# A change to a kernel

A Trainium2 kernel in raw Bass. Each change is traced through the code before it is run; then its result is given, and at the end why.

## The inputs

From the reference program:

~~~python
D_MODEL = 1024
BATCH = 1
SEQ = 512
DEPTH = 2
DEC_BATCH = 8
DEC_SEQ = 1
PAST_LEN = 1024
PAGE_SIZE = 128
N_MIXERS = 2
N_SWA_LAYERS = (DEPTH + 1) // 2
N_SSM_LAYERS = DEPTH // 2
HEAD_DIM = 64
N_HEADS = D_MODEL // HEAD_DIM
N_KV_HEADS = 4
GQA_GROUP = N_HEADS // N_KV_HEADS
WINDOW = 128
ATTN_BLOCK = WINDOW
CACHE_WIN = min(WINDOW, PAST_LEN)
PROMPT_WIN = min(WINDOW, SEQ)
SSM_GROUP = 16
N_SSM_GROUPS = D_MODEL // SSM_GROUP
SSM_STATE = 64
D_FF = 2816
CONV_W = 3
RMS_EPS = 1e-6
DT_MIN = 1e-3
DT_MAX = 1e-1
kernel_name = "swa_sink_s5_convffn_hybrid_step"
F32 = jnp.float32
~~~

The reference program's inputs, by name, type and shape:

~~~text
x_prompt: float32 [1, 512, 1024]
x_sample: float32 [8, 1, 1024]
cache_k: float32 [1, 8, 128, 4, 64]
cache_v: float32 [1, 8, 128, 4, 64]
state_ssm_re: float32 [1, 8, 64, 64]
state_ssm_im: float32 [1, 8, 64, 64]
state_conv: float32 [2, 8, 2, 5632]
norm_mix: float32 [2, 1024]
norm_ffn: float32 [2, 1024]
w_qkv: float32 [1, 1024, 1536]
w_o: float32 [1, 1024, 1024]
q_norm: float32 [1, 64]
k_norm: float32 [1, 64]
sinks: float32 [1, 16]
ssm_a_re: float32 [1, 64, 64]
ssm_a_im: float32 [1, 64, 64]
ssm_log_dt: float32 [1, 64]
ssm_b_re: float32 [1, 64, 64, 16]
ssm_b_im: float32 [1, 64, 64, 16]
ssm_c_re: float32 [1, 64, 16, 64]
ssm_c_im: float32 [1, 64, 16, 64]
ssm_d: float32 [1, 1024]
w_glu: float32 [1, 1024, 2048]
w_up: float32 [2, 1024, 5632]
conv_w: float32 [2, 3, 5632]
conv_b: float32 [2, 5632]
w_down: float32 [2, 2816, 1024]
~~~

## The kernel

This version passes the check below. Parts that the changes do not touch are left out, as marked.

~~~python
import math
from contextlib import ExitStack
import concourse.bass as bass
from concourse import mybir
ALU = mybir.AluOpType
ACT = mybir.ActivationFunctionType
AX = mybir.AxisListType
F32 = mybir.dt.float32
F32R = mybir.dt.float32r
BF16 = mybir.dt.bfloat16
P = 128
D, SEQ, NS = 1024, 512, 8
TOK = SEQ + NS
HALF = TOK // 2
KT = D // P
FF, F2 = 2816, 5632
NPAIR = FF // P // 2
HEADS, HD, KVH = 16, 64, 4
NB = SEQ // P
GROUPS, GC, ST = 64, 16, 64
CH = 8
NC = SEQ // CH
GP = GROUPS // 2
JQ = 4
NJ = GP // JQ
# ... lines 26 to 37 left out
BASE, _u = {}, 0
for _s in STAGES:
    BASE[_s[0]] = _u
# ... lines 41 to 51 left out
def trunk_program(nc, i, o):
    with ExitStack() as ctx:
        sems = {}
        def sem(name):
            if name not in sems:
                sems[name] = ctx.enter_context(nc.semaphore(name))
            return sems[name]
        cur = [(nc.sbuf_base + 63) // 64 * 64]
        def place(name, cols, dt=F32, at=None):
            size = (cols * (2 if dt == BF16 else 4) + 31) // 32 * 32
            off = cur[0] if at is None else at
            if at is None:
                cur[0] += size
            t = nc.alloc_sbuf_tensor_at(name, [P, cols], dt, offset=off)
            return t, off
        x, _ = place("x", KT * TOK)
# ... lines 68 to 72 left out
        hx_hi, HX = place("hx_hi", KT * TOK, F32R)
        hx_lo, _ = place("hx_lo", KT * TOK, F32R)
        hid_hi, D0 = place("hid_hi", NPAIR * TOK, F32R)
        hid_lo, _ = place("hid_lo", NPAIR * TOK, F32R)
        op_hi, _ = place("op_hi", KT * TOK, F32R, at=D0)
        op_lo, _ = place("op_lo", KT * TOK, F32R, at=D0 + 4 * KT * TOK)
# ... lines 79 to 84 stand in the diff
        vc, _ = place("vc", NS * 256, at=D1 + 48 * TOK + 4096)
        kc, _ = place("kc", NS * 256, at=D0 + 8 * KT * TOK)
        new_rows, _ = place("new_rows", 512, at=D0 + 8 * KT * TOK + 8192)
        probs = [place(f"probs{b}", NB * 256, at=HX + 4096 * b)[0] for b in range(2)]
        probsT = [place(f"probsT{b}", 7 * P, at=HX + 8192 + 3584 * b)[0] for b in range(2)]
        ksT, _ = place("ksT", NS * 2 * P, at=HX + 15360)
        s_st, _ = place("s_st", P, at=HX + 23552)
        s_pr, _ = place("s_pr", P, at=HX + 24064)
        s_pT, _ = place("s_pT", P, at=HX + 24576)
        qk_rms = [place(f"qk_rms{b}", TOK, at=HX + 25088 + 2112 * b)[0] for b in range(2)]
        up_row = [place(f"up_row{b}", UCOL, at=D1 + 2112 * b)[0] for b in range(2)]
        conv = [place(f"conv{b}", TOK, at=D1 + 4224 + 2112 * b)[0] for b in range(2)]
        silu_g, _ = place("silu_g", TOK, at=D1 + 8448)
        hid, _ = place("hid", TOK, at=D1 + 10560)
        toep, _ = place("toep", CH * GROUPS * GC, at=D0)
# ... lines 100 to 110 stand in the diff
        ident16, _ = place("ident16", P, BF16)
# ... lines 112 to 118 stand in the diff
        nsink_row, _ = place("nsink_row", 1)
        eps, _ = place("eps", 1)
        soft, _ = place("soft", 2 * 16)
        s_soft, _ = place("s_soft", 8)
        sq = [place(f"sq{b}", TOK)[0] for b in range(2)]
        sqs, _ = place("sqs", TOK)
        rstd, _ = place("rstd", TOK)
        cw, _ = place("cw", 44 * 3)
        cb, _ = place("cb", 44)
        cbuf, _ = place("cbuf", 2 * 44 * NS)
        pre, _ = place("pre", 44 * NS)
        crow, _ = place("crow", 44 * 10)
        h0, _ = place("h0", 2 * GP * NS)
        ah0, _ = place("ah0", 2 * GP * NS)
        x_fin, _ = place("x_fin", 2 * GP)
        mag8, _ = place("mag8", GP)
        rec, REC = place("rec", JQ * 2 * P)
        ptmp, _ = place("ptmp", 2 * JQ * 64)
        bb, BB = place("bb", 2 * GP * GC)
# ... lines 138 to 144 stand in the diff
        prm, _ = place("prm", 16 * GP, at=D0 + 8192)
        braw, _ = place("braw", 2 * GP * GC, at=D0)
        btmp, _ = place("btmp", 2 * GP * GC, at=D0 + 4096)
        assert cur[0] <= nc.sbuf_usable_end, (cur[0], nc.sbuf_usable_end)
        ps = ctx.enter_context(nc.psum_tensor("ps", [P, 8, 512], F32))
        def scratch(name, shape):
            return nc.dram_tensor(name, shape, F32).ap()
        g_scr = scratch("g_scr", (NJ, P, JQ * 2 * P))
# ... lines 153 to 161 stand in the diff
            return ps[:, 2 * u:2 * u + 2, 0:HALF]
        misc = [ps[:, 4:6, 0:HALF], ps[:, 6:8, 0:HALF]]
        w_in = [sem("w_in0"), sem("w_in1")]
        hi_done, lo_done = sem("w_hi_done"), sem("w_lo_done")
        units_done, evac = sem("units_done"), sem("evac")
        sq_done, sqs_done = sem("sq_done"), sem("sqs_done")
        hx_hi_done, hx_ready = sem("hx_hi_done"), sem("hx_ready")
        stat_done, sd_done, rstd_done = sem("stat_done"), sem("sd_done"), sem("rstd_done")
        op_ready, hid_ready = sem("op_ready"), sem("hid_ready")
        consts_in, x_in, prm_in, cache_in, conv_in = (sem(n) for n in (
# ... lines 172 to 174 left out
        crow_done, crow_out = sem("crow_done"), sem("crow_out")
        out_done = sem("out_done")
        n_out = [0]
        def loop(eng, n, first, body):
            for k in range(first):
# ... lines 180 to 185 stand in the diff
            def load_unit(stage, n):
                name, w, row, _, kt = INFO[stage]
                for b in range(2):
                    u = BASE[stage] + 2 * n + b
                    sp.wait_ge(lo_done, u + 1)
                    src = i[w][bass.ds(row + 2 * n + b, 1)].rearrange("o p c -> (o p) c")
                    sp.dma_start(w_raw[b][:, 0:kt * P], src).then_inc(w_in[b], 16)
            def load_stage(stage, first=0):
                with sp.Fori(first, INFO[stage][3] // 2) as n:
                    load_unit(stage, n)
            def store(dst, src):
# ... lines 197 to 203 stand in the diff
                sp.dma_start(sink_row[n * HEADS:(n + 1) * HEADS, :], i["sink_col"]).then_inc(consts_in, 16)
            sp.dma_start(x[:].rearrange("p (k t) -> p k t", k=KT),
# ... lines 206 to 209 left out
            for e in range(2):
                sp.dma_start(prm[64 * e:64 * e + 64, 2 * GP:3 * GP],
                             i["log_dt"][e:e + 1, :].to_broadcast([64, GP])).then_inc(prm_in, 16)
            for n, name in enumerate(("b_re", "b_im")):
                sp.dma_start(braw[:, n * GP * GC:(n + 1) * GP * GC], i[name]).then_inc(prm_in, 16)
            for n, name in enumerate(("c_re", "c_im")):
                sp.dma_start(cc[:, n * GP * GC:(n + 1) * GP * GC], i[name]).then_inc(prm_in, 16)
            for n, name in enumerate(("h0_re", "h0_im")):
                sp.dma_start(h0[:, n * GP * NS:(n + 1) * GP * NS], i[name]).then_inc(prm_in, 16)
            for t, name in ((cw, "conv_w"), (cb, "conv_b"), (cbuf, "conv_buf")):
                sp.dma_start(t[:], i[name][0]).then_inc(conv_in, 16)
# ... lines 221 to 235 left out
            store(o["k_prompt"], tiles(qkvT, 8, 2).rearrange("p (k t) -> p k t", k=2)[:, :, SEQ - P:SEQ])
            store(o["v_prompt"], tiles(qkvT, 10, 2).rearrange("p (k t) -> p k t", k=2)[:, :, SEQ - P:SEQ])
# ... lines 238 to 280 stand in the diff
                else:
# ... lines 282 to 303 stand in the diff
            for m in range(KT):
                sp.wait_ge(evac, BASE["dn11"] + m + 3)
                store(o["yT"][m * P:(m + 1) * P, :], tiles(x, m))
            sp.wait_ge(out_done, n_out[0])
        @block.gpsimd
        def _(pool):
            pl = sem("pool_step")
            done = [0]
            def after(ins, j=None):
                done[0] += 1
                ins.then_inc(pl, 1)
                pool.wait_ge(pl, done[0] if j is None else j * per[0] + done[0])
            per = [0]
            def pre_rows():
                w3 = cw[:].rearrange("p (t j) -> p t j", j=3)
                c3 = cbuf[:].rearrange("p (r t n) -> p r t n", r=2, n=NS)
                p3 = pre[:].rearrange("p (t n) -> p t n", n=NS)
                for r, out in ((0, c3[:, 0]), (1, p3)):
                    after(pool.tensor_tensor(out, c3[:, r], w3[:, :, r:r + 1].to_broadcast([P, 44, NS]),
                                             ALU.mult))
                after(pool.tensor_tensor(p3, p3, c3[:, 0], ALU.add))
                pool.sem_inc(sem("pre_done"), 1)
# ... lines 326 to 347 left out
            def tables(j):
# ... lines 349 to 374 left out
                pool.dma_start(c_scr[bass.ds(j, 1)].rearrange("o p c -> (o p) c"), rec[:]).then_inc(scr, 16)
# ... lines 376 to 384 left out
                pool.dma_start(e_scr[bass.ds(j, 1)].rearrange("o p c -> (o p) c"),
                               rec[:, 0:2 * JQ * NC]).then_inc(scr, 16)
                pool.wait_ge(scr, 48 * j + 48)
                assert done[0] - start == per[0], done[0] - start
            scr = sem("scr_out")
            per[0] = 2 * 4 + 6 * (3 + 1 + 3 + 6)
# ... lines 391 to 411 stand in the diff
                t0 = ptmp[:, 0:JQ * 64].rearrange("p (q c) -> p q c", q=JQ)
                t1 = ptmp[:, JQ * 64:JQ * 128].rearrange("p (q c) -> p q c", q=JQ)
# ... lines 414 to 418 left out
                after(tt(out[:, :, 0, :], t0, t1, ALU.subtract))
                tt(t0, z[:, 1], e[:, 0], ALU.mult)
# ... lines 421 to 429 stand in the diff
                act.wait_ge(w_in[b], 8 * (u - b) + 16)
                act.wait_ge(units_done, u + 1)
                act.activation(w_hi[b][:, 0:kt * P], w_raw[b][:, 0:kt * P], ACT.Copy).then_inc(hi_done, 1)
            def norm_in(n, k, b, slots=2):
                if not (n == 0 and isinstance(k, int) and k < 2):
                    act.wait_ge(sqs_done, n * KT + k + 1 - slots)
                act.activation(sq[b][:], tiles(x, k), ACT.Square).then_inc(sq_done, 1)
# ... lines 437 to 442 stand in the diff
            def stage(name, work, last_k=None):
                n = INFO[name][3] // 2
                kt = INFO[name][4]
                nxt = ORDER.index(name) + 1
                k_next = STAGES[nxt][4] if nxt < len(STAGES) else None
                def body(it, k):
                    for b in range(2):
                        u = BASE[name] + 2 * it + b
                        if k:
                            split(u + 2, b, k)
                        if name in NORM_OF and isinstance(it, int) and it == 0 and b == 0:
                            norm_sd(NORM_OF[name])
                        work(it, b, u)
                first = 1 if name[:2] == "up" or name == "qkv" else 0
                for it in range(first):
                    body(it, kt)
# ... lines 459 to 465 stand in the diff
            split(0, 0, KT)
            split(1, 1, KT)
# ... lines 468 to 475 left out
            for t in range(10):
                act.wait_ge(evac, BASE["qkv"] + t + 3)
                if t >= 2:
                    act.wait_ge(sem("qk_stat"), t - 1)
                act.activation(sq[t % 2][:], tiles(qkvT, t), ACT.Square).then_inc(sem("qk_sq"), 1)
# ... lines 481 to 542 left out
            def residual(n):
                def work(it, b, u):
                    act.wait_ge(evac, u + 3)
                    norm_in(n, 2 * it + b, b)
                return work
            def ffn(layer, half):
# ... lines 549 to 553 left out
                def up(it, b, u):
# ... lines 555 to 560 left out
                    act.activation(conv[b][:], up_row[b][:, 2:UCOL], ACT.Identity,
                                   scale=cw[:, bass.ds(t * 3 + 2, 1)],
                                   bias=cb[:, bass.ds(t, 1)]).then_inc(conv_first, 1)
                    if b == 0:
# ... lines 565 to 569 left out
                        act.activation(silu_g[:], conv[0][:], ACT.Silu).then_inc(silu_done, 1)
                if layer == 0 and half == 0:
                    act.wait_ge(sem("attn_stored"), 1)
                if layer == 1 and half == 0:
                    act.wait_ge(crow_out, 1)
                    act.wait_ge(conv_in, 96)
# ... lines 576 to 581 left out
            norm_sd(2)
            for j in range(NJ):
# ... lines 584 to 615 stand in the diff
            ffn(1, 0)
            ffn(1, 1)
        @block.vector
        def _(dve):
            dv = sem("dve_step")
            done = [0]
            def after(ins):
                done[0] += 1
                ins.then_inc(dv, 1)
                dve.wait_ge(dv, done[0])
            def split(u, b, kt):
                dve.wait_ge(hi_done, u + 1)
                dve.tensor_tensor(w_lo[b][:, 0:kt * P], w_raw[b][:, 0:kt * P],
                                  w_hi[b][:, 0:kt * P].bitcast(F32), ALU.subtract).then_inc(lo_done, 1)
            def norm_in(n, k, b, first=False):
                dve.wait_ge(sq_done, n * KT + k + 1)
                if first:
                    dve.tensor_copy(sqs[:], sq[b][:]).then_inc(sqs_done, 1)
                else:
                    dve.wait_ge(sqs_done, n * KT + k)
                    dve.tensor_tensor(sqs[:], sqs[:], sq[b][:], ALU.add).then_inc(sqs_done, 1)
# ... lines 637 to 641 left out
            def norm_rstd(n):
                dve.wait_ge(sd_done, n + 1)
                dve.reciprocal(rstd[:], sq[0][:]).then_inc(rstd_done, 1)
                dve.wait_ge(rstd_done, n + 1)
            def stage(name, take, work=None):
                n = INFO[name][3] // 2
                kt = INFO[name][4]
                nxt = ORDER.index(name) + 1
                k_next = STAGES[nxt][4] if nxt < len(STAGES) else None
                def body(it, k):
                    for b in range(2):
                        u = BASE[name] + 2 * it + b
                        waits_norm = name in NORM_OF and isinstance(it, int) and it == 0 and b == 0
                        if waits_norm:
                            split(u + 2, b, k)
                            norm_rstd(NORM_OF[name])
                        if take:
                            take(it, b, u)
                        if k and not waits_norm:
                            split(u + 2, b, k)
                        if work:
                            work(it, b, u)
                first = 1 if name[:2] == "up" or name == "qkv" or name in PREPARES else 0
                for it in range(first):
                    body(it, kt)
                with dve.Fori(first, n - 1) as it:
                    body(it, kt)
                body(n - 1, k_next)
            dve.memset(eps[:], EPS)
# ... lines 671 to 677 stand in the diff
                norm_in(0, k, k % 2, k == 0)
            split(0, 0, KT)
# ... lines 680 to 682 left out
            tt, ts, stt = dve.tensor_tensor, dve.tensor_scalar, dve.scalar_tensor_tensor
# ... lines 684 to 816 left out
            def residual(name, n=None):
                def take(it, b, u):
                    m = 2 * it + b
                    dve.wait_ge(units_done, u + 3)
                    tt(halves(tiles(x, m)), acc(b), halves(tiles(x, m)), ALU.add).then_inc(evac, 1)
                def work(it, b, u):
                    if n is not None:
                        dve.wait_ge(evac, u + 3)
                        norm_in(n, 2 * it + b, b, isinstance(it, int) and it == 0 and b == 0)
                stage(name, take, work)
            def ffn(layer, half):
# ... lines 828 to 847 left out
                def work(it, b, u):
# ... lines 849 to 853 left out
                    stt(c[:, 0:SEQ], up_row[b][:, 0:SEQ], cw[:, bass.ds(t * 3, 1)], c[:, 0:SEQ],
                        ALU.mult, ALU.add).then_inc(conv_part, 1)
                    tt(c[:, SEQ:TOK], c[:, SEQ:TOK], pre[:, bass.ds(t * NS, NS)], ALU.add)
                    dve.wait_ge(conv_part, n + 1)
                    stt(c[:, 0:SEQ], up_row[b][:, 1:1 + SEQ], cw[:, bass.ds(t * 3 + 1, 1)], c[:, 0:SEQ],
                        ALU.mult, ALU.add).then_inc(conv_done, 1)
# ... lines 860 to 862 left out
                    else:
                        dve.wait_ge(silu_done, hb + it + 1)
                        dve.wait_ge(conv_done, n + 1)
                        if not (hb == 0 and isinstance(it, int) and it == 0):
                            dve.wait_ge(hid_ready, hb + it)
                        tt(hid[:], silu_g[:], c[:], ALU.mult).then_inc(hid_prod, 1)
                stage(f"up{layer}{half}", take, work)
                hid_lo_of(NPAIR - 1)
                residual(f"dn{layer}{half}", 2 if (layer, half) == (0, 1) else None)
# ... lines 872 to 890 stand in the diff
                v = [ps[:, 2 * b + ri, 0:288].rearrange("p (q c) -> p q c", q=JQ) for ri in range(2)]
                e = rots[b][:].rearrange("p (r q c) -> p r q c", r=2, q=JQ)
# ... lines 893 to 905 left out
                ins.then_inc(sem("v_used"), 1)
                if j >= 2:
                    dve.wait_ge(sem("x_done"), j - 1)
                for ri in range(2):
                    for q in range(JQ):
                        at = (ri * JQ + q) * NC
                        ins = dve.tensor_tensor_scan(
                            zst[b][:, at:at + NC],
                            mag8[:, JQ * j + q:JQ * j + q + 1].to_broadcast([P, NC]),
# ... lines 915 to 940 stand in the diff
            ffn(1, 0)
            ffn(1, 1)
        @block.tensor
        def _(pe):
            def unit(stage, n, b, hi, lo, kwait=None):
# ... lines 946 to 948 left out
                pe.wait_ge(evac, u + 1)
                for k in range(kt):
# ... lines 951 to 953 left out
                    for h in range(2):
                        c0 = k * TOK + h * HALF
# ... lines 956 to 960 left out
                ins.then_inc(units_done, 1)
# ... lines 962 to 967 left out
            def stage(name, hi, lo, ready):
                unit(name, 0, 0, hi, lo, ready)
                if name in NORM_OF:
                    norm_stat(NORM_OF[name])
                unit(name, 0, 1, hi, lo)
                with pe.Fori(1, INFO[name][3] // 2) as n:
# ... lines 974 to 980 stand in the diff
                if t >= 2:
                    pe.wait_ge(sem("qk_sd"), t - 1)
                elif t == 0:
                    pe.wait_ge(sd_done, 1)
# ... lines 985 to 991 left out
            pe.wait_ge(evac, BASE["wo"] + 2)
# ... lines 993 to 1014 left out
            for n in range(NS):
                for p in range(2):
                    for e in range(2):
                        r = slice(64 * e, 64 * e + 64)
                        c0 = n * 8 + p * 4
# ... lines 1020 to 1031 left out
            for n in range(NS):
                for p in range(2):
                    for e in range(2):
                        c0 = n * HEADS + p * 8 + e * 4
# ... lines 1036 to 1061 left out
            def turn(a):
# ... lines 1063 to 1069 left out
                for blk in range(NB):
                    for prev in ((0,) if blk == 0 else (1, 0)):
                        slot = 2 * blk - prev
                        c0 = blk * 256 + (0 if prev else P)
# ... lines 1074 to 1099 left out
            pe.wait_ge(op_ready, 9)
# ... lines 1101 to 1103 left out
            stage("up01", hx_hi, hx_lo, None)
            stage("dn01", hid_hi, hid_lo, (hid_ready, NPAIR))
# ... lines 1106 to 1131 stand in the diff
                        for e in range(2):
                            g = 2 * gp + e
                            c0 = (gp * 2 + ri) * P + 64 * e
# ... lines 1135 to 1138 left out
            def outputs(j):
                pe.wait_ge(sem(f"c_in{j % 2}"), 16 * (j // 2 + 1))
                pe.wait_ge(sem("x_done"), j + 1)
                if j == 0:
                    pe.wait_ge(sem("toep_in"), 16 * CH)
                    pe.wait_ge(sem("x_seeded"), 1)
                    pe.wait_ge(sem("rsb_done"), 1)
                if j >= 2:
                    pe.wait_ge(sem("yc_done"), j - 1)
                c5 = recs[j % 2][:].rearrange("p (q r n) -> p q r n", q=JQ, r=2)
                t3 = toep[:].rearrange("p (m g) -> p m g", g=GROUPS)
                for q in range(JQ):
                    gp = JQ * j + q
                    for e in range(2):
# ... lines 1153 to 1156 left out
                        for ri in range(2):
                            c0 = (gp * 2 + ri) * XW
                            ins = pe.matmul(out, c5[r, q, ri, :], xst[r, c0:c0 + 72], start=False,
                                            stop=(ri == 1))
# ... lines 1161 to 1173 stand in the diff
            stage("dn11", hid_hi, hid_lo, (hid_ready, 3 * NPAIR))
def kernel(**inputs):
# ... lines 1176 to 1198 left out
    prev, same = np.where(c > r, 0.0, off), np.where(c <= r, 0.0, off)
    d["masks"] = np.concatenate([off, same, prev, same, prev, same, prev, same], 1).astype(b16)
# ... lines 1201 to 1207 stand in the diff
    d["cache_v"] = a["cache_v"][0].reshape(NS, P, KVH * HD)
    d["a_re"] = a["ssm_a_re"][0].reshape(GP, P).T
# ... lines 1210 to 1222 left out
    arrays, ins, res = {}, {}, {}
# ... lines 1224 to 1226 left out
        ins[name] = nc.dram_tensor(f"in_{name}", v.shape, _mybir.dt.from_np(v.dtype), kind="ExternalInput").ap()
# ... lines 1228 to 1243 left out
~~~

## The check

Each version is built for the chip and then run in the instruction-level simulator with its race detector on. The run must end, and the outputs must be finite and agree with the reference within bounds. A version can fail by a data race, a semaphore race, a deadlock, NaN or inf, wrong values, a read of memory that it has not written, or a refusal by the build. The simulator fills memory that was never written with NaN and refuses most reads of bytes that still belong to an earlier tile. The race detector takes semaphore waits and drains, with what follows from them, as order. Queue order serves between TensorE's matmuls and transposes, except in the row-tile case below; on another engine it does not order a compute instruction's write after an earlier compute instruction's read, whatever the distance. It also counts as data races, when nothing orders them, two engines on one PSUM bank and 32-partition quadrant, reads included; two matmuls from different row tiles of one tiling mode into one bank and quadrant; and two Pool instructions in which different Q7 cores both read or both write the same 16 partitions, the cores being counted from each operand's start partition. A wait on an engine's compute instruction covers its earlier compute instructions. Most reads of SBUF or PSUM bytes last written under another tensor's name are refused, padding included.

## Change 1, to the kernel above

~~~diff
--- before.py
+++ after.py
@@ -79,6 +79,7 @@
         D1 = cur[0]
         XW = NC + NS + 1
         UW = NC + 2 * NS
+        YW = NC + NS
         cur[0] += 4 * (GROUPS * UW + 2 * GP * XW)
         qkvT, _ = place("qkvT", 12 * TOK, at=D1)
         vtok, _ = place("vtok", NB * 256, at=D1 + 48 * TOK)
@@ -100,11 +101,15 @@
         recs = [place(f"recs{b}", JQ * 2 * P, at=D0 + 32768 + 4096 * b)[0] for b in range(2)]
         rots = [place(f"rots{b}", 2 * JQ * NC, at=D0 + 40960 + 2048 * b)[0] for b in range(2)]
         wst, _ = place("wst", GP * 2 * P, at=HX)
-        yc, _ = place("yc", GROUPS * (NC + NS), at=HX)
+        yc = [place(f"yc{b}", CH * YW, at=HX + 4 * CH * YW * b)[0] for b in range(2)]
+        z_raw, _ = place("z_raw", KT * TOK, at=HX + 8 * CH * YW)
         u_in, _ = place("u_in", GROUPS * UW, at=D1)
         xst, _ = place("xst", GP * 2 * XW, at=D1 + 4 * GROUPS * UW)
-        h_ssm, _ = place("h_ssm", KT * TOK, at=D1 + 4 * GROUPS * UW)
-        y_in, _ = place("y_in", KT * TOK, at=D1)
+        hg, _ = place("hg", KT * TOK, at=D1 + 4 * GROUPS * UW)
+        z_hi, _ = place("z_hi", KT * TOK, F32R, at=D1)
+        z_lo, _ = place("z_lo", KT * TOK, F32R, at=D1 + 4 * GROUPS * UW)
+        glu_in = [place(f"glu_in{b}", TOK, at=D0 + 2112 * b)[0] for b in range(2)]
+        glu_out, _ = place("glu_out", TOK, at=D0 + 4224)
         ones, _ = place("ones", P)
         bdiag, _ = place("bdiag", P)
         ident, _ = place("ident", P)
@@ -112,7 +117,9 @@
         masks, _ = place("masks", 1024, BF16)
         gains, _ = place("gains", 4 * KT)
         qk_gain, _ = place("qk_gain", 2)
-        dskip, _ = place("dskip", KT)
+        dskip, _ = place("dskip", GROUPS)
+        step_sel, _ = place("step_sel", CH)
+        rstd_u, _ = place("rstd_u", UW)
         sink, _ = place("sink", HEADS)
         nsink, _ = place("nsink", HEADS)
         sink_row, _ = place("sink_row", 1)
@@ -138,7 +145,9 @@
         cc, CC = place("cc", 2 * GP * GC)
         NL = 9
         pw, _ = place("pw", NL * 2 * 2 * GP)
+        ccd, _ = place("ccd", 4 * JQ * 2 * 2 * GC, at=BB)
         rsb, _ = place("rsb", GROUPS * GC, at=BB)
+        skip_d, _ = place("skip_d", GROUPS * GC, at=REC)
         vrot = [place(f"vrot{b}", JQ * NC, at=REC + 1024 * b)[0] for b in range(2)]
         vtmp = [place(f"vtmp{b}", JQ * NC, at=REC + 2048 + 1024 * b)[0] for b in range(2)]
         zst = [place(f"zst{b}", 2 * JQ * NC, at=CC + 2048 * b)[0] for b in range(2)]
@@ -153,9 +162,11 @@
         c_scr = scratch("c_scr", (NJ, P, JQ * 2 * P))
         e_scr = scratch("e_scr", (NJ, P, 2 * JQ * NC))
         h_scr = scratch("h_scr", (D, TOK))
-        y_scr = scratch("y_scr", (D, TOK))
+        y_scr = scratch("y_scr", (NJ, P, CH * YW))
         def tiles(t, k, n=1, w=TOK):
             return t[:, bass.ds(k * w, n * w)]
+        def g_slot(j):
+            return (rec if j == 0 else recs[j % 2]), sem("g_first" if j == 0 else f"g_in{j % 2}")
         def halves(ap):
             return ap.rearrange("p (h n) -> p h n", h=2)
         def acc(u):
@@ -180,6 +191,11 @@
                 body(k)
             with eng.Fori(first, n) as k:
                 body(k)
+        def ccd_view(j):
+            n = JQ * 2 * 2 * GC
+            return ccd[:, (j % 4) * n:(j % 4 + 1) * n].rearrange("p (q r e c) -> p q r e c", q=JQ, r=2, e=2)
+        def by_step(ap):
+            return ap.rearrange("p (c s) -> p s c", s=CH)
         block = ctx.enter_context(nc.Block())
         @block.sync
         def _(sp):
@@ -197,7 +213,8 @@
                 sp.dma_start(dst, src).then_inc(out_done, 16)
                 n_out[0] += 16
             for t, name in ((ones, "ones"), (bdiag, "bdiag"), (ident, "ident"), (ident16, "ident16"),
-                            (masks, "masks"), (gains, "gains"), (qk_gain, "qk_gain"), (dskip, "dskip")):
+                            (masks, "masks"), (gains, "gains"), (qk_gain, "qk_gain"), (dskip, "dskip"),
+                            (step_sel, "step_sel")):
                 sp.dma_start(t[:], i[name]).then_inc(consts_in, 16)
             sp.dma_start(sink[:], i["sinks"].to_broadcast([P, HEADS])).then_inc(consts_in, 16)
             for n in range(NS):
@@ -238,43 +255,49 @@
             sp.wait_ge(out_done, n_out[0])
             sp.sem_inc(sem("attn_stored"), 1)
             load_stage("wo", 1)
-            for s in ("up00", "dn00", "up01", "dn01"):
+            for s in ("up00", "dn00", "up01"):
                 load_stage(s)
             def conv_out(layer):
                 sp.wait_ge(crow_done, 44 * (layer + 1))
                 store(o["conv_rows"][layer], crow[:])
                 store(o["conv_second"][layer], cbuf[:, 44 * NS:2 * 44 * NS])
-            conv_out(0)
-            load_unit("glu", 0)
-            sp.wait_ge(out_done, n_out[0])
-            sp.sem_inc(crow_out, 1)
-            for t, name in ((cw, "conv_w"), (cb, "conv_b"), (cbuf, "conv_buf")):
-                sp.dma_start(t[:], i[name][1]).then_inc(conv_in, 16)
             sp.wait_ge(sem("scr_out"), 16 * 3 * NJ)
-            sp.wait_ge(units_done, BASE["glu"] + 2)
-            for j in range(NJ):
-                if j >= 2:
-                    sp.wait_ge(sem("resp_done"), j - 1)
-                sp.dma_start(recs[j % 2][:], g_scr[j]).then_inc(sem(f"g_in{j % 2}"), 16)
-            for k in range(KT):
-                sp.wait_ge(sem("h_done"), k + 1)
-                sp.dma_start(h_scr[k * P:(k + 1) * P, :], tiles(h_ssm, k)).then_inc(sem("h_out"), 16)
-            sp.wait_ge(sem("h_out"), 16 * KT)
-            sp.wait_ge(sem("u_zeroed"), 1)
+            sp.dma_start(rec[:], g_scr[0]).then_inc(sem("g_first"), 16)
             u3 = u_in[:].rearrange("p (g c) -> p g c", g=GROUPS)
             h3 = h_scr.rearrange("(g c) t -> c g t", c=GC)
-            for s in range(CH):
-                sp.dma_start(u3[GC * s:GC * (s + 1), :, NS:NS + NC],
-                             h3[:, :, s * NC:(s + 1) * NC]).then_inc(sem("u_in"), 16)
-            sp.dma_start(u3[0:GC, :, 0:NS], h3[:, :, SEQ:TOK]).then_inc(sem("u_in"), 16)
-            sp.dma_start(u3[P - GC:P, :, NS + NC:UW], h3[:, :, SEQ:TOK]).then_inc(sem("u_in"), 16)
-            sp.wait_ge(sem("rsb_done"), 1)
+            def u_tile(k):
+                sp.wait_ge(sem(f"h_out{k % 2}"), 16 * (k // 2 + 1))
+                g = slice(CH * k, CH * (k + 1))
+                for s in range(CH):
+                    sp.dma_start(u3[GC * s:GC * (s + 1), g, NS:NS + NC],
+                                 h3[:, g, s * NC:(s + 1) * NC]).then_inc(sem("u_in"), 16)
+                sp.dma_start(u3[0:GC, g, 0:NS], h3[:, g, SEQ:TOK]).then_inc(sem("u_in"), 16)
+                sp.dma_start(u3[P - GC:P, g, NS + NC:UW], h3[:, g, SEQ:TOK]).then_inc(sem("u_in"), 16)
+            load_unit("dn01", 0)
+            load_unit("dn01", 1)
+            sp.wait_ge(sem("u_zeroed"), 1)
+            for k in range(KT):
+                if k % 2 == 0:
+                    load_unit(*(("dn01", 2 + k // 2) if k < 4 else ("glu", k // 2 - 2)))
+                sp.wait_ge(sem("h_done"), k + 1)
+                sp.dma_start(h_scr[k * P:(k + 1) * P, :], tiles(hg, k)).then_inc(sem(f"h_out{k % 2}"), 16)
+                if k >= 1:
+                    u_tile(k - 1)
+            sp.wait_ge(units_done, BASE["glu"] + 2)
+            for j in range(1, NJ):
+                if j >= 3:
+                    sp.wait_ge(sem("resp_done"), j - 1)
+                buf, landed = g_slot(j)
+                sp.dma_start(buf[:], g_scr[j]).then_inc(landed, 16)
+                if j == 2:
+                    u_tile(KT - 1)
+            sp.wait_ge(sem("rsb_full"), 1)
             sp.wait_ge(sem("toep_zeroed"), 1)
             for t in range(CH):
                 n = GC * (t + 1)
                 sp.dma_start(toep[0:n, t * GROUPS * GC:(t + 1) * GROUPS * GC],
                              rsb[P - n:P, :]).then_inc(sem("toep_in"), 16)
-            for j in range(NJ):
+            def load_step(j):
                 if j >= 2:
                     sp.wait_ge(sem("y_mm"), j - 1)
                     sp.wait_ge(sem("x_done"), j - 1)
@@ -282,22 +305,32 @@
                     sp.wait_ge(sem("resp_done"), NJ)
                 sp.dma_start(recs[j % 2][:], c_scr[j]).then_inc(sem(f"c_in{j % 2}"), 16)
                 sp.dma_start(rots[j % 2][:], e_scr[j]).then_inc(sem(f"e_in{j % 2}"), 16)
-            y3 = yc[:].rearrange("p (g c) -> p g c", g=GROUPS)
-            yd3 = y_scr.rearrange("(g c) t -> c g t", c=GC)
-            sp.wait_ge(sem("yc_done"), NJ)
-            for t in range(CH):
-                sp.dma_start(yd3[:, :, t * NC:(t + 1) * NC],
-                             y3[GC * t:GC * (t + 1), :, NS:NS + NC]).then_inc(sem("y_out"), 16)
-            sp.dma_start(yd3[:, :, SEQ:TOK], y3[0:GC, :, 0:NS]).then_inc(sem("y_out"), 16)
-            sp.wait_ge(sem("x_fin_done"), 2)
+            load_step(0)
+            load_step(1)
+            for j in range(NJ):
+                sp.wait_ge(sem("yc_done"), j + 1)
+                sp.dma_start(y_scr[j], yc[j % 2][:]).then_inc(sem("y_out"), 16)
+                if j + 2 < NJ:
+                    load_step(j + 2)
+                sp.wait_ge(sem("y_out"), 16 * (j + 1))
+                if j >= 2:
+                    sp.wait_ge(sem(f"z_in{j % 2}"), 16 * 9 * (j // 2))
+                src = y_scr[j].rearrange("(t c) (g n) -> g c t n", c=GC, g=CH)
+                zt = tiles(z_raw, j)
+                for g in range(CH):
+                    sp.dma_start(zt[GC * g:GC * (g + 1), 0:SEQ].rearrange("c (t n) -> c t n", t=CH),
+                                 src[g, :, :, NS:YW]).then_inc(sem(f"z_in{j % 2}"), 16)
+                sp.dma_start(zt[:, SEQ:TOK], src[:, :, 0, 0:NS]).then_inc(sem(f"z_in{j % 2}"), 16)
+            conv_out(0)
+            sp.wait_ge(sem("x_fin_done"), NJ)
+            sp.wait_ge(sem("v_used"), NJ)
             store(o["x_fin"], x_fin[:])
             store(o["xs_new"], ah0[:])
-            sp.dma_start(h_ssm[:].rearrange("p (k t) -> p k t", k=KT),
-                         h_scr.rearrange("(k p) t -> p k t", p=P)).then_inc(sem("hy_in"), 16)
-            sp.wait_ge(sem("y_out"), 16 * (CH + 1))
-            sp.dma_start(y_in[:].rearrange("p (k t) -> p k t", k=KT),
-                         y_scr.rearrange("(k p) t -> p k t", p=P)).then_inc(sem("hy_in"), 16)
-            load_stage("glu", 1)
+            sp.wait_ge(out_done, n_out[0])
+            sp.sem_inc(crow_out, 1)
+            for t, name in ((cw, "conv_w"), (cb, "conv_b"), (cbuf, "conv_buf")):
+                sp.dma_start(t[:], i[name][1]).then_inc(conv_in, 16)
+            load_stage("glu", 2)
             for s in ("up10", "dn10", "up11", "dn11"):
                 load_stage(s)
             conv_out(1)
@@ -391,21 +424,36 @@
             for j in range(NJ):
                 tables(j)
             done[0] = start + NJ * per[0]
-            pool.wait_ge(units_done, BASE["glu"] + 2)
-            pool.wait_ge(evac, BASE["glu"] + 2)
+            def block_diagonals(j):
+                d = ccd_view(j)
+                if j >= 4:
+                    pool.wait_ge(sem("resp_done"), j - 3)
+                c4 = cc[:].rearrange("p (r q c) -> p q r c", r=2, q=GP)
+                for e in range(2):
+                    r = slice(64 * e, 64 * e + 64)
+                    after(pool.tensor_copy(d[r, :, :, e, :], c4[r, JQ * j:JQ * (j + 1)]))
+                pool.sem_inc(sem("ccd_done"), 1)
+            after(pool.memset(ccd[:], 0.0))
+            for j in range(4):
+                block_diagonals(j)
+            pool.wait_ge(hid_ready, 2 * NPAIR)
+            pool.wait_ge(crow_done, 44)
             u3 = u_in[:].rearrange("p (g c) -> p g c", g=GROUPS)
             pool.memset(u3[:, :, 0:NS], 0.0)
             pool.memset(u3[:, :, NS + NC:UW], 0.0).then_inc(sem("u_zeroed"), 1)
+            pool.wait_ge(units_done, BASE["glu"] + 2)
             pool.memset(toep[:], 0.0).then_inc(sem("toep_zeroed"), 1)
-            pool.wait_ge(conv_in, 96)
-            pre_rows()
+            for j in range(4, NJ):
+                block_diagonals(j)
             x4 = xst[:].rearrange("p (q r c) -> p q r c", q=GP, r=2)
-            pool.wait_ge(sem("h_out"), 16 * KT)
+            for b in range(2):
+                pool.wait_ge(sem(f"h_out{b}"), 8 * KT)
             pool.memset(x4[:, :, :, NS:NS + 1], 0.0)
-            h4 = h0[:].rearrange("p (r q n) -> p q r n", r=2, q=GP)
+            h4 = h0[:].rearrange("p (r q n) -> p r q n", r=2, q=GP)
             for ri in range(2):
-                ins = pool.tensor_copy(x4[:, :, ri, 0:NS], h4[:, :, ri, :])
+                ins = pool.tensor_copy(x4[:, :, ri, 0:NS], h4[:, ri])
             ins.then_inc(sem("x_seeded"), 1)
+            f3 = x_fin[:].rearrange("p (q r) -> p q r", r=2)
             for j in range(NJ):
                 z = zst[j % 2][:].rearrange("p (r q c) -> p r q c", r=2, q=JQ)
                 e = rots[j % 2][:].rearrange("p (r q c) -> p r q c", r=2, q=JQ)
@@ -421,9 +469,10 @@
                 after(tt(t1, z[:, 0], e[:, 1], ALU.mult))
                 tt(out[:, :, 1, :], t0, t1, ALU.add).then_inc(sem("x_done"), 1)
                 pool.wait_ge(sem("x_done"), j + 1)
-            f3 = x_fin[:].rearrange("p (q r) -> p q r", r=2)
-            pool.tensor_copy(f3.rearrange("p q (r o) -> p q r o", o=1),
-                             x4[:, :, :, XW - 1:XW]).then_inc(sem("x_fin_done"), 1)
+                pool.tensor_copy(f3[:, JQ * j:JQ * (j + 1)].rearrange("p q (r o) -> p q r o", o=1),
+                                 x4[:, JQ * j:JQ * (j + 1), :, XW - 1:XW]).then_inc(sem("x_fin_done"), 1)
+            pool.wait_ge(conv_in, 96)
+            pre_rows()
         @block.scalar
         def _(act):
             def split(u, b, kt):
@@ -437,6 +486,12 @@
                 if n in HX_NORM:
                     act.activation(tiles(hx_hi, k), tiles(x, k), ACT.Copy,
                                    scale=gains[:, bass.ds(n * KT + k, 1)]).then_inc(hx_hi_done, 1)
+                if n == 2:
+                    g = gains[:, bass.ds(n * KT + k, 1)]
+                    act.activation(hg[:, bass.ds(k * TOK, SEQ)].rearrange("p (s c) -> p s c", s=CH),
+                                   by_step(x[:, bass.ds(k * TOK, SEQ)]), ACT.Copy, scale=g)
+                    act.activation(hg[:, bass.ds(k * TOK + SEQ, NS)], x[:, bass.ds(k * TOK + SEQ, NS)],
+                                   ACT.Copy, scale=g).then_inc(sem("h_done"), 1)
             def norm_sd(n):
                 act.wait_ge(stat_done, n + 1)
                 act.activation(halves(sq[0][:]), misc[0], ACT.Sqrt, bias=eps[:]).then_inc(sd_done, 1)
@@ -459,7 +514,7 @@
                 with act.Fori(first, n - 1) as it:
                     body(it, kt)
                 body(n - 1, k_next)
-            act.wait_ge(consts_in, 16 * 17)
+            act.wait_ge(consts_in, 16 * 18)
             act.wait_ge(x_in, 16)
             for k in range(KT):
                 norm_in(0, k, k % 2)
@@ -584,32 +639,30 @@
                 act.wait_ge(sem("resp_done"), j + 1)
                 act.activation(wst[:, j * 1024:j * 1024 + 512], ps[:, 2 * (j % 2), :],
                                ACT.Copy).then_inc(sem("wst_act"), 1)
-            act.activation(rsb[:].rearrange("p (c q e) -> p e q c", c=GC, e=2),
-                           ps[:, 6:8, :].rearrange("p e (q c) -> p e q c", c=GC),
+            act.activation(rsb[:].rearrange("p (c b g) -> p b g c", c=GC, b=2),
+                           ps[:, 6:8, :].rearrange("p b (g c) -> p b g c", c=GC),
                            ACT.Copy).then_inc(sem("rsb_done"), 1)
+            def z_part(j):
+                act.wait_ge(sem(f"z_in{j % 2}"), 16 * 9 * (j // 2 + 1))
+                act.activation(by_step(z_hi[:, j * TOK:j * TOK + SEQ]),
+                               z_raw[:, j * TOK:j * TOK + SEQ].rearrange("p (s c) -> p s c", s=CH), ACT.Copy)
+                act.activation(z_hi[:, j * TOK + SEQ:(j + 1) * TOK], z_raw[:, j * TOK + SEQ:(j + 1) * TOK],
+                               ACT.Copy).then_inc(sem("z_hi"), 1)
             for j in range(NJ):
+                if j >= 1:
+                    z_part(j - 1)
                 act.wait_ge(sem("y_mm"), j + 1)
-                act.activation(yc[:, j * 576:(j + 1) * 576].rearrange("p (q e c) -> p e q c", q=JQ, e=2),
+                if j >= 2:
+                    act.wait_ge(sem("y_out"), 16 * (j - 1))
+                act.activation(yc[j % 2][:].rearrange("p (q e c) -> p e q c", q=JQ, e=2),
                                ps[:, 4 + 2 * (j % 2):6 + 2 * (j % 2), 0:288].rearrange("p e (q c) -> p e q c", q=JQ),
-                               ACT.Copy).then_inc(sem("yc_done"), 1)
-            for k in range(KT):
-                act.wait_ge(sem("yd_done"), k + 1)
-                zf = sq[k % 2]
-                if k >= 2:
-                    act.wait_ge(op_ready, 9 + k - 1)
-                act.activation(zf[:, 0:SEQ].rearrange("p (c s) -> p s c", s=CH),
-                               tiles(y_in, k)[:, 0:SEQ].rearrange("p (s c) -> p s c", s=CH),
-                               ACT.Gelu_apprx_tanh)
-                act.activation(zf[:, SEQ:TOK], tiles(y_in, k)[:, SEQ:TOK],
-                               ACT.Gelu_apprx_tanh).then_inc(sem("z_gelu"), 1)
-                act.wait_ge(sem("z_gelu"), k + 1)
-                act.activation(tiles(op_hi, k), zf[:], ACT.Copy).then_inc(sem("z_hi"), 1)
-            prepare3 = residual(3)
+                               ACT.Gelu_apprx_tanh).then_inc(sem("yc_done"), 1)
+            z_part(NJ - 1)
             def glu(it, b, u):
                 if b == 1:
                     act.wait_ge(units_done, u + 3)
                     act.wait_ge(evac, u + 2)
-                    act.activation(halves(conv[1][:]), acc(1), ACT.Tanh, scale=0.5).then_inc(sem("tanh_done"), 1)
+                    act.activation(halves(glu_in[1][:]), acc(1), ACT.Tanh, scale=0.5).then_inc(sem("tanh_done"), 1)
                     act.wait_ge(sem("glu_done"), it + 1)
                     norm_in(3, it, 0, slots=1)
             stage("glu", glu)
@@ -671,7 +724,7 @@
             dve.sem_inc(lo_done, 2)
             dve.sem_inc(evac, 2)
             after(dve.memset(soft[:], 0.0))
-            dve.wait_ge(consts_in, 16 * 17)
+            dve.wait_ge(consts_in, 16 * 18)
             dve.tensor_scalar(nsink[:], sink[:], -1.0, None, ALU.mult)
             after(dve.tensor_scalar(nsink_row[:], sink_row[:], -1.0, None, ALU.mult))
             for k in range(KT):
@@ -872,19 +925,53 @@
             residual("wo", 1)
             ffn(0, 0)
             ffn(0, 1)
-            norm_rstd(2)
-            for k in range(KT):
-                g = gains[:, 2 * KT + k:2 * KT + k + 1]
-                hk, xk = tiles(h_ssm, k), tiles(x, k)
-                stt(hk[:, 0:SEQ].rearrange("p (s c) -> p s c", s=CH),
-                    xk[:, 0:SEQ].rearrange("p (c s) -> p s c", s=CH), g,
-                    rstd[:, 0:SEQ].rearrange("p (c s) -> p s c", s=CH), ALU.mult, ALU.mult)
-                stt(hk[:, SEQ:TOK], xk[:, SEQ:TOK], g, rstd[:, SEQ:TOK], ALU.mult,
-                    ALU.mult).then_inc(sem("h_done"), 1)
+            dve.wait_ge(sem("resp_done"), 1)
+            tt(skip_d[:].rearrange("p (c g) -> p c g", c=GC),
+               dskip[:].rearrange("p (o g) -> p o g", o=1).to_broadcast([P, GC, GROUPS]),
+               ident[:, P - GC:P].rearrange("p (c o) -> p c o", o=1).to_broadcast([P, GC, GROUPS]),
+               ALU.mult).then_inc(sem("skip_made"), 1)
+            sel = rstd_u[:, NS:NS + NC]
+            per_step = rstd[:, 0:SEQ].rearrange("p (c s) -> p s c", s=CH)
+            u3 = u_in[:].rearrange("p (g c) -> p g c", g=GROUPS)
+            def scale_u(k):
+                v = u3[:, CH * k:CH * (k + 1), :]
+                tt(v, v, rstd_u[:].rearrange("p (o c) -> p o c", o=1).to_broadcast([P, CH, UW]),
+                   ALU.mult).then_inc(sem("u_ready"), 1)
             for j in range(NJ):
                 dve.wait_ge(sem("resp_done"), j + 1)
                 dve.tensor_copy(wst[:, j * 1024 + 512:(j + 1) * 1024],
                                 ps[:, 2 * (j % 2) + 1, :]).then_inc(sem("wst_dve"), 1)
+                if j < 4:
+                    dve.wait_ge(sd_done, 3)
+                    q = slice(j * TOK // 4, (j + 1) * TOK // 4)
+                    ins = dve.reciprocal(rstd[:, q], sq[0][:, q])
+                    if j == 3:
+                        ins.then_inc(rstd_done, 1)
+                        dve.wait_ge(rstd_done, 3)
+                if j == 4:
+                    dve.tensor_copy(rstd_u[:, 0:NS], rstd[:, SEQ:TOK])
+                    dve.tensor_copy(rstd_u[:, NS + NC:UW], rstd[:, SEQ:TOK])
+                    after(ts(sel, per_step[:, 0], step_sel[:, 0:1], None, ALU.mult))
+                    for s in range(1, CH):
+                        after(stt(sel, per_step[:, s], step_sel[:, s:s + 1], sel, ALU.mult, ALU.add))
+                if j >= 5:
+                    dve.wait_ge(sem("u_in"), 16 * (CH + 2) * KT)
+                    scale_u(j - 5)
+            dve.wait_ge(sem("rsb_done"), 1)
+            dve.wait_ge(sem("skip_made"), 1)
+            tt(rsb[:], rsb[:], skip_d[:], ALU.add).then_inc(sem("rsb_full"), 1)
+            dve.wait_ge(sem("rsb_full"), 1)
+            for k in range(3, KT):
+                scale_u(k)
+            def z_part(j):
+                dve.wait_ge(sem("z_hi"), j + 1)
+                dve.wait_ge(sem("x_fin_done"), j + 1)
+                dve.wait_ge(sem(f"z_in{j % 2}"), 16 * 9 * (j // 2 + 1))
+                c0 = j * TOK
+                tt(by_step(z_lo[:, c0:c0 + SEQ]), z_raw[:, c0:c0 + SEQ].rearrange("p (s c) -> p s c", s=CH),
+                   by_step(z_hi[:, c0:c0 + SEQ].bitcast(F32)), ALU.subtract)
+                tt(z_lo[:, c0 + SEQ:c0 + TOK], z_raw[:, c0 + SEQ:c0 + TOK],
+                   z_hi[:, c0 + SEQ:c0 + TOK].bitcast(F32), ALU.subtract).then_inc(op_ready, 1)
             a4 = ah0[:].rearrange("p (r q n) -> p r q n", r=2, q=GP)
             for j in range(NJ):
                 b = j % 2
@@ -915,26 +1002,20 @@
                             vrot[ri][:, q * NC:(q + 1) * NC], 0.0, ALU.mult, ALU.add)
                 ins.then_inc(sem("z_done"), 1)
                 dve.wait_ge(sem("z_done"), j + 1)
-            dve.wait_ge(sem("v_used"), NJ)
-            dve.sem_inc(sem("x_fin_done"), 1)
-            dve.wait_ge(sem("hy_in"), 32)
-            for k in range(KT):
-                stt(tiles(y_in, k), tiles(h_ssm, k), dskip[:, k:k + 1], tiles(y_in, k), ALU.mult,
-                    ALU.add).then_inc(sem("yd_done"), 1)
-            for k in range(KT):
-                dve.wait_ge(sem("z_hi"), k + 1)
-                tt(tiles(op_lo, k), sq[k % 2][:], tiles(op_hi, k).bitcast(F32),
-                   ALU.subtract).then_inc(op_ready, 1)
+                if j >= 4:
+                    z_part(j - 4)
+            for j in range(4, NJ):
+                z_part(j)
             def glu(it, b, u):
                 dve.wait_ge(units_done, u + 3)
                 if b == 0:
-                    dve.tensor_copy(halves(conv[0][:]), acc(0)).then_inc(evac, 1)
+                    dve.tensor_copy(halves(glu_in[0][:]), acc(0)).then_inc(evac, 1)
                     dve.wait_ge(evac, u + 3)
                 else:
                     dve.wait_ge(sem("tanh_done"), it + 1)
-                    stt(hid[:], conv[1][:], 1.0, conv[0][:], ALU.add, ALU.mult).then_inc(evac, 1)
+                    stt(glu_out[:], glu_in[1][:], 1.0, glu_in[0][:], ALU.add, ALU.mult).then_inc(evac, 1)
                     dve.wait_ge(evac, u + 3)
-                    stt(tiles(x, it), hid[:], 0.5, tiles(x, it), ALU.mult, ALU.add).then_inc(sem("glu_done"), 1)
+                    stt(tiles(x, it), glu_out[:], 0.5, tiles(x, it), ALU.mult, ALU.add).then_inc(sem("glu_done"), 1)
                     dve.wait_ge(sem("glu_done"), it + 1)
                     norm_in(3, it, 0, isinstance(it, int) and it == 0)
             stage("glu", None, glu)
@@ -974,7 +1055,7 @@
                     for b in range(2):
                         unit(name, n, b, hi, lo)
             pe.sem_inc(units_done, 2)
-            pe.wait_ge(consts_in, 16 * 17)
+            pe.wait_ge(consts_in, 16 * 18)
             stage("qkv", hx_hi, hx_lo, (hx_ready, 0))
             for t in range(10):
                 pe.wait_ge(sem("qk_sq"), t + 1)
@@ -1106,26 +1187,28 @@
             norm_stat(2)
             pe.wait_ge(evac, BASE["glu"] + 2)
             for j in range(NJ):
-                g5 = recs[j % 2][:].rearrange("p (q r n) -> p q r n", q=JQ, r=2)
-                pe.wait_ge(sem(f"g_in{j % 2}"), 16 * (j // 2 + 1))
+                buf, landed = g_slot(j)
+                g4 = buf[:].rearrange("p (q r n) -> p q r n", q=JQ, r=2)
+                pe.wait_ge(landed, 16 * (1 if j == 0 else (j + 1) // 2))
+                pe.wait_ge(sem("ccd_done"), j + 1)
                 if j >= 2:
                     pe.wait_ge(sem("wst_act"), j - 1)
                     pe.wait_ge(sem("wst_dve"), j - 1)
                 for q in range(JQ):
                     gp = JQ * j + q
-                    for e in range(2):
-                        r = slice(64 * e, 64 * e + 64)
-                        for ri in range(2):
-                            c0 = ri * GP * GC + gp * GC
-                            pe.matmul(ps[:, 6 + e, gp * GC:(gp + 1) * GC], g5[r, q, ri, :],
-                                      cc[r, c0:c0 + GC], start=(ri == 0), stop=(ri == 1))
+                    c0 = (gp % 16) * 2 * GC
+                    for ri in range(2):
+                        pe.matmul(ps[:, 6 + gp // 16, c0:c0 + 2 * GC], g4[:, q, ri, :],
+                                  ccd_view(j)[:, q, ri], start=(ri == 0), stop=(ri == 1))
                     for ri in range(2):
                         m = 2 * q + ri
                         ins = pe.transpose(ps[:, 2 * (j % 2) + m // 4, (m % 4) * P:(m % 4) * P + P],
-                                           g5[:, q, ri, :], ident[:])
+                                           g4[:, q, ri, :], ident[:])
                 ins.then_inc(sem("resp_done"), 1)
             def states_in(j):
-                pe.wait_ge(sem("v_used"), j - 1) if j >= 2 else None
+                pe.wait_ge(sem("u_ready"), j + 1)
+                if j >= 2:
+                    pe.wait_ge(sem("v_used"), j - 1)
                 for q in range(JQ):
                     gp = JQ * j + q
                     for ri in range(2):
@@ -1161,13 +1244,12 @@
                 ins.then_inc(sem("y_mm"), 1)
             pe.wait_ge(sem("wst_act"), NJ)
             pe.wait_ge(sem("wst_dve"), NJ)
-            pe.wait_ge(sem("u_in"), 16 * (CH + 2))
             for j in range(NJ + 2):
                 if j < NJ:
                     states_in(j)
                 if j >= 2:
                     outputs(j - 2)
-            stage("glu", op_hi, op_lo, (op_ready, 9))
+            stage("glu", z_hi, z_lo, (op_ready, 9))
             stage("up10", hx_hi, hx_lo, (hx_ready, 2 * KT))
             stage("dn10", hid_hi, hid_lo, (hid_ready, 2 * NPAIR))
             stage("up11", hx_hi, hx_lo, None)
@@ -1201,7 +1283,8 @@
     g = np.stack([a["norm_mix"][0], a["norm_ffn"][0], a["norm_mix"][1], a["norm_ffn"][1]])
     d["gains"] = g.reshape(4, KT, P).transpose(2, 0, 1).reshape(P, 4 * KT)
     d["qk_gain"] = np.concatenate([np.stack([a["q_norm"][0], a["k_norm"][0]], 1)] * 2)
-    d["dskip"] = a["ssm_d"][0].reshape(KT, P).T
+    d["dskip"] = np.tile(a["ssm_d"][0].reshape(GROUPS, GC).T, (CH, 1))
+    d["step_sel"] = np.kron(np.eye(CH), np.ones((GC, 1))).astype(f)
     d["sinks"] = a["sinks"]
     d["sink_col"] = a["sinks"].reshape(HEADS, 1)
     d["cache_k"] = a["cache_k"][0].reshape(NS, P, KVH * HD)
~~~

### Trace

**Step 1. Hunks, in order.**
- YW=72. `yc` becomes two 2304-byte buffers at HX, `z_raw` sits at HX+4608, and `hg`/`z_lo` lie on xst's bytes. `z_hi` lies on u_in, `glu_in`/`glu_out` at D0.
- `dskip` is widened; `step_sel` and `rstd_u` are new. `ccd` lies at BB (with rsb), `skip_d` at REC (with rec).
- `y_scr` is (8,128,576). Helpers: `g_slot`, `ccd_view`, `by_step`.
- Sync: consts 17→18, dn01/glu loads interleaved with h_scr and u_in transfers, g loads, `load_step`, a per-j y round trip, `conv_out(0)` later.
- Pool: block diagonals, earlier u zeroing, per-j x_fin, later `pre_rows`.
- Scalar: `hg` in `norm_in(2)`, rsb order, `z_part`, gelu from PSUM.
- Vector: skip_d, split reciprocal, rstd_u, `scale_u`, `z_part`, glu buffers.
- Tensor: 128-row response matmuls in banks 6,7, `u_ready`, glu operands. Host: dskip, step_sel.

**Step 2. Constants.** Nine tables, one sink and eight sink_row DMAs give 18, and all three waits say `16 * 18`. `step_sel` is kron(eye(8), ones(16,1)), [128,8]; dskip is [128,64]. Both match their tiles. The definition of `f` is left out.

**Step 3. Can the interleaved loads deadlock?** dn01 has 8 units. `load_unit("dn01", 1)` waits for lo_done BASE+3, meaning dn01 unit 0 is split, which up01's last body does. `u_zeroed` needs `hid_ready` 22 and `crow_done` 44, which up01 supplies without units 2 and up. At k=0, units 4,5 need splits of 2,3, made in dn01's trip 0. At k=4, glu units 0,1 need dn01 splits 6,7 (trip 2); at k=6, glu 2,3 need glu splits 0,1 (trip 3). `h_done` k+1 comes from the scalar engine without waiting on any DMA. `load_stage("glu", 2)` continues at unit 4. No cycle appears. What Pool waits for inside `tables` is left out.

**Step 4. hg to u_in.** `hg` occupies D1+20480 to D1+37120, above the up-stage buffers, which end at D1+12640. Attention's bytes there are dead behind `attn_stored` and the wo units. `by_step` stores tokens as (s c), and `h3[:, g, s * NC:(s + 1) * NC]` reads that. `u_tile(k-1)` waits for `h_out{(k-1)%2}` while only transfers up to k are issued, so its parity has no later increment. `u_in` is waited on at its total, 16·10·8. The zero columns are ordered by `u_zeroed`. Pool writes xst over hg only after both `h_out` reach 64, four transfers each.

**Step 5. Response slots.** j=0 uses rec, after scr_out's full count. j=1 waits g_in1≥16, j=2 g_in0≥16, j=7 g_in1≥64, and `(j + 1) // 2` gives 1,1,4. Buffer j%2 was last read by j-2, and `resp_done` j-1 covers that. `ccd` is zeroed once; slot j%4 is rewritten after `resp_done` j-3, meaning j-4 finished. Each Pool copy is inside `after`, so the half-partition copies and the memset, which use different cores, are ordered. Output columns are (gp%16)·32+e·16+c in bank 6+gp//16, each accumulation pair finishing before the next starts. Rows of the other e meet zeros. A 128-row operand leaves no row tiles to collide.

**Step 6. rsb, skip_d, toep.** The scalar view `p (c b g)` gives c·64+32b+2(gp%16)+e = c·64+g, the earlier layout. rsb overwrites ccd after `resp_done` 8. skip_d overwrites rec after `resp_done` 1, when PE has read rec. Its entry is dskip[112+c,g] at column c·64+g, the lag-zero rows, and `rsb[P - n:P, :]` places those at s=t. Decode in rows 0:16 meets t=0's lag-zero rows, so it gets D too. The toep DMA waits for `rsb_full`, and vrot reuses REC only after the vector wait on `rsb_full`.

**Step 7. rstd.** The quarters are 0,130,260,390,520; the last increments `rstd_done` and is waited on, covering the others. At j=4 the decode copies are followed by instructions in `after`, whose waits cover them. Row 16s+c selects step s. Columns 0:8 and 72:80 carry decode rstd, so zeros stay zero. `scale_u(k)` covers groups 8k..8k+7, what `states_in(k)` uses after `u_ready` k+1. The vector wait on u_in at j=5 needs sync's j=2 `u_tile(7)`, which comes before any `resp_done` wait of sync's loop. That is no cycle.

**Step 8. Does yc or z_raw strike wst still in use?** PE order puts states_in(0..j+2) before outputs(j). yc ends at HX+4608, inside wst tiles 0 and 1; yc0 is written after states_in(2). z_raw j ends at 4608+2080(j+1) against 4096(j+3) consumed: 6688 against 12288 at j=0, 12928 against 24576 at j=3, 21248 against the whole 32768 at j=7. yc reuse waits `y_out` 16(j-1), which is transfer j-2. z_in per parity has nine DMAs, and the next group on that parity waits for the earlier total, so no wait meets foreign increments.

**Step 9. z_hi over u_in, z_lo over xst.** z_hi j ends at 2080(j+1); outputs(j) has released u_in to 2560(j+1). z_lo j ends at 2080(j+1); xst is released to 2336(j+1), and the Pool read of the last column is covered by `sem("x_fin_done"), j + 1`. Later Pool writes start at 2336(j+1), past it. The chain y_mm → yc_done → y_out → z_in orders PE's reads first.

**Step 10. Circular waits in the last loop.** Vector j=4 waits on z_hi 1, from scalar's z_part(0) after sync's j=0 round trip. That needs outputs(0), which needs states_in(2) and `v_used` 1. load_step(4), at sync's j=2, needs outputs(2), states_in(4) and `v_used` 3. Each dependency reaches an earlier vector trip, so it moves. Banks: states 0–3, outputs 4–7 guarded by `yc_done` and `rsb_done`.

**Step 11. Is the last DMA shape legal?** `zt[:, SEQ:TOK]` is [128,8], and `src[:, :, 0, 0:NS]` is [8,16,8] in DRAM. Both have 1024 elements, and row 16g+c matches in order. The SBUF side has its partitions in dim 0 only, so its addressing is sound. Whether the builder demands equal ranks is not shown, and the Trainium skill does not say. This stays an open risk.

**Step 12. The tail.** `op_ready` gains 8 as before. glu_in at D0 is written after glu units, behind PE's toep reads. `conv_out(0)` stores cbuf before the layer-1 reload through `out_done`; `pre_rows` waits for `conv_in` 96. `x_fin` and `ah0` stores wait for x_fin_done 8 and v_used 8. New space is some 576 bytes.

**Step 13. Weighing.** No race, cycle or wrong index followed from the printed lines. The remaining doubt is the unequal ranks of Step 11. The riskiest new access is z_lo over live xst, closed by `dve.wait_ge(sem("x_fin_done"), j + 1)` with the z_in wait. The forecast is a pass.

Verdict before the run: it passes the check (chance of passing: 75 in 100).

### Result

The version passed the check.

## Why change 1 passed

A near version failed with a semaphore race:

~~~text
SemaphoreRace: SP (I-365) waits for semaphore $138 h_out >= 16, which can be met by SP (I-361) (incremented it to 16) and also by SP (I-363) (incremented it to 32): on hardware the wait may pass after either.
~~~

From that version to this one:

~~~diff
--- before.py
+++ after.py
@@ -267,5 +267,5 @@
             h3 = h_scr.rearrange("(g c) t -> c g t", c=GC)
             def u_tile(k):
-                sp.wait_ge(sem("h_out"), 16 * (k + 1))
+                sp.wait_ge(sem(f"h_out{k % 2}"), 16 * (k // 2 + 1))
                 g = slice(CH * k, CH * (k + 1))
                 for s in range(CH):
@@ -281,5 +281,5 @@
                     load_unit(*(("dn01", 2 + k // 2) if k < 4 else ("glu", k // 2 - 2)))
                 sp.wait_ge(sem("h_done"), k + 1)
-                sp.dma_start(h_scr[k * P:(k + 1) * P, :], tiles(hg, k)).then_inc(sem("h_out"), 16)
+                sp.dma_start(h_scr[k * P:(k + 1) * P, :], tiles(hg, k)).then_inc(sem(f"h_out{k % 2}"), 16)
                 if k >= 1:
                     u_tile(k - 1)
@@ -447,5 +447,6 @@
                 block_diagonals(j)
             x4 = xst[:].rearrange("p (q r c) -> p q r c", q=GP, r=2)
-            pool.wait_ge(sem("h_out"), 16 * KT)
+            for b in range(2):
+                pool.wait_ge(sem(f"h_out{b}"), 8 * KT)
             pool.memset(x4[:, :, :, NS:NS + 1], 0.0)
             h4 = h0[:].rearrange("p (r q n) -> p r q n", r=2, q=GP)
@@ -946,5 +947,6 @@
                     ins = dve.reciprocal(rstd[:, q], sq[0][:, q])
                     if j == 3:
-                        after(ins)
+                        ins.then_inc(rstd_done, 1)
+                        dve.wait_ge(rstd_done, 3)
                 if j == 4:
                     dve.tensor_copy(rstd_u[:, 0:NS], rstd[:, SEQ:TOK])
~~~

The change splits one bulk transfer into a pipeline: the h_scr store of tile k is issued, then `u_tile(k - 1)` waits for the store before it. Two stores can thus be in flight. On one semaphore, `sp.wait_ge(sem("h_out"), 16 * (k + 1))` at k=0 asks for 16 while two DMAs have each been issued with an increment of 16. The message says exactly this: I-365 waits for `h_out >= 16`, which I-361 or I-363 can meet. Only the h_scr stores raise `h_out`, so I-361 and I-363 are the stores of tiles 0 and 1.

The passing version names the semaphore by parity, `sem(f"h_out{k % 2}")`. When `u_tile(k-1)` waits, the only later store issued, tile k, is on the other semaphore. The next store on the same parity, k+1, is issued only after that wait. So 16·((k-1)//2+1) is a total. Pool waits for 8·8=64 on each parity, four stores each.

The last hunk mends another fault, which the message does not report. With `after(ins)` norm 2 never raised `rstd_done`, so the count would stay one short of the n + 1 that a later `norm_rstd(n)` waits for.

The DMA page of the Trainium skill gives the chip's side: completions of two DMAs sharing a semaphore can mix, so the count does not show that the first has landed. The u_in transfers could then read h_scr before tile 0 is there. No run on hardware is shown.

The old kernel's waits on `h_out`, one on sync and one on Pool, were both for `16 * KT`, a total no subset could meet.

The trace in hindsight. Step 4 decided it: "its parity has no later increment" is the property whose absence the near version's message reports, and the recount agrees (four stores per parity, 64 each; u_in 16·10·8=1280). Step 8 applies the same test to z_in: nine DMAs, 144 per group, and the next group of that parity waits for 16·9·(j//2) first.

Step 3's "without waiting on any DMA" is false: `h_done` needs x tiles from dn01, whose weights come through `w_in`, and the scalar engine's own `split(u + 2, b, k)`, ahead of `norm_in` in the same body, waits on `w_in`. The units that sync loads beforehand still supply it, so no cycle follows.

The run settles the open doubt of Step 11 on unequal ranks: the build accepted it. Step 3 also rested on left-out lines of `tables`; the pass closes that.

To carry over. When one bulk DMA wait is split into per-tile waits with the next DMA already issued, check that each wait's value is the total of everything issued so far on that semaphore, leaving out only increments ordered after those the wait counts; otherwise alternate semaphores and wait on one before reissuing on it.
